# A change to a kernel

A Trainium2 kernel in raw Bass. Each change is traced through the code before it is run; then its result is given, and at the end why.

## The inputs

From the reference program:

~~~python
D_MODEL = 1024
BATCH = 1
SEQ = 256
DEPTH = 1
A_HEADS = 8
A_HEAD_DIM = 128
IDX_HEADS = 8
IDX_DIM = 64
TOPK_MAX = 256
Q_BLOCK = 128
REL_BUCKETS = 32
REL_MAX_DIST = 128
B_HEADS = 8
B_HEAD_DIM = D_MODEL // B_HEADS
B_CHUNK = 64
C_HEADS = 4
C_QK_DIM = 256
C_V_DIM = 512
C_CHUNK = 128
N_GROUPS = 4
EXPERTS_PER_GROUP = 8
N_EXPERTS = N_GROUPS * EXPERTS_PER_GROUP
EXPERT_TOPK = 2
D_EXPERT = 512
EPS = 1e-6
A_WIDTH = A_HEADS * A_HEAD_DIM
B_WIDTH = B_HEADS * B_HEAD_DIM
C_QK_WIDTH = C_HEADS * C_QK_DIM
C_V_WIDTH = C_HEADS * C_V_DIM
IN_SPLITS = (A_WIDTH, A_WIDTH, A_WIDTH, IDX_HEADS * IDX_DIM, IDX_DIM, IDX_HEADS,
             B_WIDTH, B_WIDTH, B_WIDTH, B_WIDTH,
             C_QK_WIDTH, C_QK_WIDTH, C_V_WIDTH, C_V_WIDTH,
             D_MODEL, D_MODEL, D_MODEL)
N_IN = sum(IN_SPLITS)
DEPTH_2 = 2
N_A = DEPTH_2 // 2
N_B = DEPTH_2 - N_A
D_FF = ((8 * D_MODEL // 3 + 127) // 128) * 128
FFN_RES_SCALE = 0.5
D_A = 2 * D_MODEL
CHUNK = 128
SGU_GROUPS = 8
def setup_inputs(seed=0):
    out = dict(first_inputs(seed))
    for name, value in second_inputs(seed + 1).items():
        if name != "x":
            out[name + "_2"] = value
    return out
def setup_inputs(seed=0):
    import zlib
    import numpy as np
    out = dict(_drawn_inputs(seed))
    spreads = {}
    factors = {'norm2_g': 2.765,
     'hgrn_norm_g': 4.145,
     'router_group_b': 64.0,
     'router_expert_b': 8.0,
     'ffn_norm_2': 3.866,
     'mix_norm_2': 3.916,
     'a_ln_g_2': 33.074,
     'a_ln_b_2': 32.238,
     'a_b_s_2': 4.81,
     'kv_norm_2': 20.349,
     'final_norm_2': 8.328}
    for name, (base, spread) in spreads.items():
        noise = np.random.default_rng([zlib.crc32(name.encode()), seed]).standard_normal(out[name].shape)
        drawn = base * np.exp(spread * noise) if base else spread * noise
        out[name] = jnp.asarray(drawn.astype(out[name].dtype))
    for name, factor in factors.items():
        out[name] = (out[name] * factor).astype(out[name].dtype)
    return out
~~~

## The kernel

This version passes the check below. Parts that the changes do not touch are left out, as marked.

~~~python
from contextlib import ExitStack
import numpy as np
import concourse.bass as bass
from concourse import mybir
F32 = mybir.dt.float32
F32R = mybir.dt.float32r
U32 = mybir.dt.uint32
I32 = mybir.dt.int32
ALU = mybir.AluOpType
ACT = mybir.ActivationFunctionType
AX = mybir.AxisListType.X
NR = 5
# ... lines 13 to 16 left out
BIG = 1e30
# ... lines 18 to 22 left out
C_ID, C_ONE, C_J, C_SU, C_SL, C_UI, C_IOTA, C_CM = range(0, 1024, 128)
C_LV = 1024
# ... lines 25 to 38 left out
class Waits:
    def __init__(self, e, at, dry):
        self.e, self.at, self.dry, self.past = e, at, dry, {}
    def wait_ge(self, *key):
        if key not in self.at:
            assert self.dry, key
            return
        s, v = self.at[key]
        if self.past.get(id(s), 0) < v:
            self.past[id(s)] = v
# ... lines 49 to 55 stand in the diff
        for b in list(self.gens):
            for _ in range(b[1]):
                if next(b[0], "end") == "end":
                    self.gens.remove(b)
                    break
    def join(self):
        while self.gens:
            if next(self.gens[0][0], "end") == "end":
                self.gens.pop(0)
# ... lines 65 to 67 left out
        self.succ, self.final, self.raw, self.after = None, None, None, None
        if prev:
            prev.succ = self
class Piece:
    def __init__(self, seq, load, view, n, ada=None, **info):
        self.seq, self.load, self.view, self.n, self.ada = seq, load, view, n, ada
        self.j = len(seq)
        self.g, self.k, self.m, self.b = [info.get(q) for q in "gkmb"]
        self.end, self.name, self.kind = info.get("end", False), info.get("name"), info.get("kind")
        self.width = info.get("width", 512)
        self.after = None
        load.final = self
        seq.append(self)
# ... lines 81 to 90 left out
def build(nc, a, out, scr):
    with ExitStack() as ctx:
        base = (nc.sbuf_base + 31) // 32 * 32
        placed = [0]
        def mem(off, n):
            placed[0] += 1
            return nc.alloc_sbuf_tensor_at(f"m{placed[0]}", [128, n], F32, offset=base + 4 * off)[:, :]
        def hl(offh, offl, n):
            return rv(v256(mem(offh, n))), rv(v256(mem(offl, n)))
        bank = [ctx.enter_context(nc.psum_tensor(f"bank{i}", [128, 512], F32)) for i in range(8)]
        signals, at, prefix = {}, {}, [""]
        def then_inc(ins, name, *keys, by=1):
            name = prefix[0] + name
            if name not in signals:
                signals[name] = Signal(ctx.enter_context(nc.semaphore(name)))
            s = signals[name]
            s.n += by
            for k in keys:
                at[k] = (s, s.n)
            ins.then_inc(s.sem, by)
# ... lines 111 to 114 left out
        VT = mem(22144, 128)
# ... lines 116 to 133 left out
        def K(c, n=128):
            return KC[:, c:c + n]
# ... lines 136 to 141 left out
        plan, G = [], {}
        tails, counts = {}, {}
        loads, XL, OL = [], {}, {}
        def load(dst, src, slot=None, release=None):
            if slot is None:
                kind, n = "raw", NR
                c = counts.get(kind, 0)
                counts[kind] = c + 1
                slot = (kind, c % n)
            ld = Load(len(loads), slot, tails.get(slot), dst, src, release)
            ld.raw = slots[slot]
            tails[slot] = ld
            loads.append(ld)
            return ld
        def plan_gemm1(name, W, kc, col0, ncols, width=512):
# ... lines 157 to 169 left out
        def plan_gemm2(name, W, kc, cols, evenodd=False):
# ... lines 171 to 189 left out
        def expert_src(e, s):
            W = a[("expert_w_gate", "expert_w_up", "expert_w_down")[s // 2]][0, e]
# ... lines 192 to 280 left out
        plan_gemm1("so", a["a_w_out_2"][0], 16, 0, 1024)
        plan_ffn(1)
        plan_ffn(2)
        wkv = a["w_kv_2"]
# ... lines 285 to 294 stand in the diff
            p.before = None
            if p.ada is None:
                p.slot = s % NH
                p.H, p.L = hs[p.slot][:, 0:p.n], ls[p.slot][:, 0:p.n]
# ... lines 299 to 303 left out
        def skey(p, what):
            return (what, p.j)
# ... lines 306 to 356 left out
        ST = rv(mem(26912, 2048)).rearrange("p (q n) -> p q n", q=NQ)
# ... lines 358 to 364 left out
        osg, ohg, oT = [[mem(39456 + 1024 * i + 512 * t, 512) for t in range(2)] for i in range(3)]
        oD, oG, of = mem(21504, 256), mem(21760, 64), osg[0]
# ... lines 367 to 369 left out
        class Norm:
            def __init__(self, name, gain, src, ready, oT=35360, row=None):
                self.name, self.gain, self.src, self.ready = name, gain, src, ready
                self.sq, self.ss, self.half = tiny(4), tiny(2), tiny(2)
                self.T = hl(oT, oT + 2048, 2048)
                self.row = row is not None and mem(row, 256)
        def gain_of(o):
            return lambda c: VT[:, o + c:o + c + 1]
        def halves(what, *head):
            return [[(what, *head, t, q) for t in range(2)] for q in range(2)]
        xt = [x[:, t, :] for t in range(2)]
# ... lines 381 to 387 stand in the diff
        kvT = hl(39456, 41504, 2048)
        fbuf = []
        for n in range(4):
            o = 24864 if n else 39456
            fbuf.append([rv(v256(mem(o + 512 * i, 512))) for i in range(4)] + [mem(o + 2048, 512), mem(o + 2560, 512)])
        zu, zv = mem(24864, 4096), mem(28960, 4096)
# ... lines 394 to 402 stand in the diff
            z_at[0] += n
# ... lines 404 to 419 left out
        def heads(head):
            gens, h = [], 0
            while h < 8 or gens:
                if h < 8 and len(gens) < 5:
                    gens.append(head(h))
                    h += 1
# ... lines 426 to 442 stand in the diff
            had = dict(w.past)
# ... lines 444 to 452 left out
        def tensor(e, w):
            ticks = Ticks()
            holder, turn = {}, {"m": 0, "s": 0}
            def take(which, *key):
                if which in turn:
                    i = 4 * (which == "s") + turn[which] % 4
                    turn[which] += 1
                else:
                    i = which
                if i in holder:
                    w.wait_ge("taken", holder[i])
                holder[i] = key
                where_is[key] = i
                return bank[i]
            def full(ins, *key):
                then_inc(ins, f"full{where_is[key]}", ("full", key))
            def used(ins, p, *keys):
                then_inc(ins, "used", skey(p, "used"),
                         *[("full", k) for k in keys])
            def three(o, s, m, first, last, skip=False):
                e.matmul(o, s[0], m[0], start=first, stop=False, skip_group_check=skip)
                e.matmul(o, s[0], m[1], start=False, stop=False, skip_group_check=skip)
                return e.matmul(o, s[1], m[0], start=False, stop=last, skip_group_check=skip)
# ... lines 476 to 483 stand in the diff
            def gemm1(name, X, ready, at=None):
                o = {}
                for p in walk(name):
                    if at and (p.g, p.k) in at:
                        enter(*at[p.g, p.k])
                    w.wait_ge(*skey(p, "L"))
                    for i in range(p.m):
                        k = p.k + i
                        w.wait_ge(*ready(k))
                        for t in range(2):
                            if k == 0:
                                o[t] = take("m", name, p.g, t)
                            rows = slice(128 * t, 128 * t + 128)
# ... lines 497 to 503 stand in the diff
                    if p.k == 0:
                        if kc > 8:
# ... lines 506 to 512 stand in the diff
                        w.wait_ge(*ready(k))
                        ins = three(o[p.b][:, c:c + 256], parts(p, 128 * i, 128), (X[0][:, k, :], X[1][:, k, :]),
                                    k == 0, k == kc - 1)
                    used(ins, p, *([(name, p.g, p.b) if kc > 8 else (name, p.g)] if p.end else []))
            def turn_pair(key, src, c, D=None):
                b = take("s", *key)
                for i in range(4):
# ... lines 520 to 523 left out
                    else:
                        w.wait_ge(("f2" if key[0] == "kv" else key[0]) + "D", i % 2)
# ... lines 526 to 532 left out
            def ada(g, q):
                for p in walk(("ada", g, q)):
# ... lines 535 to 545 left out
                    if g in (6, 7, 8, 9):
                        b = take("s", "adap", g)
                        half = 64 * (g % 2)
# ... lines 549 to 958 left out
            def enter(N, part):
                for t in range(2):
                    w.wait_ge(*N.ready[part][t])
                for cp in (2 * part, 2 * part + 1):
                    b = take("m", N.name, cp)
                    for i in range(4):
                        c = 2 * cp + i // 2
                        ins = e.transpose(b[:, 128 * i:128 * i + 128], N.src[i % 2][:, 128 * c:128 * c + 128], K(C_ID))
                    full(ins, N.name, cp)
            def row(N):
                b = take("s", "row", N.name)
                for t in range(2):
                    w.wait_ge(N.name + "D", t)
                    ins = e.matmul(b[:, 128 * t:128 * t + 128], K(C_ONE), nD[:, 128 * t:128 * t + 128], start=True, stop=True)
                full(ins, "row", N.name)
# ... lines 974 to 1038 left out
            def mix():
                for _ in range(9):
                    yield
                for n in range(10):
# ... lines 1043 to 1050 left out
                        full(ins, "mix", n)
                    if n >= 2:
# ... lines 1053 to 1099 stand in the diff
            w.wait_ge("ident")
            b = take("m", "c")
            full(e.transpose(b[:, 0:8], vv2[0:8, :], K(C_ID)[0:8, 0:8]), "c")
# ... lines 1103 to 1108 left out
            w.wait_ge("rows", 0)
# ... lines 1110 to 1117 left out
            w.wait_ge("rows", 1)
# ... lines 1119 to 1127 left out
            for p in walk("ik"):
                w.wait_ge(*skey(p, "L"))
# ... lines 1130 to 1133 left out
            for p in walk("iw"):
                w.wait_ge(*skey(p, "L"))
                for t in range(2):
                    b = take("m", "iw", t)
                    rows = slice(128 * t, 128 * t + 128)
# ... lines 1139 to 1169 left out
            def m1_ready(k):
# ... lines 1171 to 1184 left out
            for p in walk("kk"):
                w.wait_ge(*skey(p, "L"))
                if p.g in (1, 2):
                    enter(nm[1], p.g - 1)
                b = take("m", "kk2", p.g)
                for k in range(8):
# ... lines 1191 to 1205 stand in the diff
            split = [0]
            def inc(ins, what, *keys):
                then_inc(ins, "act_" + what, *keys)
            def taken(ins, *key, also=()):
                then_inc(ins, f"bank{where_is[key]}_act", ("taken", key), *also)
            def got(*key):
                w.wait_ge("full", key)
                return bank[where_is[key]]
            def ahead(p):
                ahead_to(reach(p))
            def ahead_to(n):
                while split[0] < n:
                    q = plan[split[0]]
                    split[0] += 1
                    if q.ada is None:
                        w.wait_ge("ld", q.load.n)
                        if q.before:
                            w.wait_ge(*skey(q.before, "used"))
                        if q.after:
                            w.wait_ge(*q.after)
                        inc(e.activation(rv(fit(q.H, q.view.shape)), q.view, ACT.Copy), "h", skey(q, "H"))
            def walk(name):
# ... lines 1228 to 1235 stand in the diff
                    if p.end and ev:
                        ev(p)
            def copier(dst, ntot=None, scale=None, key=None):
# ... lines 1239 to 1263 left out
            def turned_high(name, T, cp, gain=None):
# ... lines 1265 to 1268 left out
                else:
                    for q in range(2):
                        inc(e.activation(T[0][:, 2 * cp + q, :], b[:, 256 * q:256 * q + 256], ACT.Copy,
                                         scale=gain(2 * cp + q)), "turn", (name + "H", cp))
# ... lines 1273 to 1488 left out
            def entered(N, part, keep=False):
                high(N, part, keep)
                for t in range(2):
                    square(N, t, part)
                if part:
                    mean_root(N)
# ... lines 1495 to 1537 left out
            def sgu_norm():
# ... lines 1539 to 1548 left out
                for _ in range(9):
                    yield
# ... lines 1551 to 1583 stand in the diff
                then_inc(e.dma_start(vv0[o:o + n, :], ap.rearrange("(r n) -> r n", n=128)), "rows_in0", ("rows", 0), by=16)
# ... lines 1585 to 1593 left out
            then_inc(e.dma_start(vv3[9:17, :], a["final_norm_g"].rearrange("(r n) -> r n", n=128)), "rows_in1", ("rows", 1),
# ... lines 1595 to 1614 left out
            first = [p.j for p in G["first"]]
# ... lines 1616 to 1740 left out
            ffn(1, nf[2])
            ffn(2, keep=True)
            for p in walk("kk"):
# ... lines 1744 to 1764 stand in the diff
            then_inc(e.dma_start(out[0, 128:256, :], x[:, 1, :]), "out1", ("out_done", 1), by=16)
        acc_free = {7: ("full", ("ada", 6)), 9: ("full", ("ada", 8)), 5: ("full", ("ada", 4)), 11: ("full", ("ada", 10)),
                    6: ("oaL", 1), 8: ("full", ("co", 3, 1)), 10: ("bs", "B", 3)}
        def vector(e, w):
            ticks = Ticks()
            split = [0]
            links = [0]
            def inc(ins, what, *keys):
                then_inc(ins, "dve_" + what, *keys)
            def taken(ins, *key, also=()):
                then_inc(ins, f"bank{where_is[key]}_dve", ("taken", key), *also)
            def got(*key):
                w.wait_ge("full", key)
                return bank[where_is[key]]
            def then(ins):
                links[0] += 1
                then_inc(ins, "dve_chain", ("chain", links[0]))
                w.wait_ge("chain", links[0])
            def ahead(p):
                ahead_to(reach(p))
            def ahead_to(n):
                while split[0] < n:
# ... lines 1787 to 1791 left out
                    w.wait_ge(*skey(q, "H"))
                    if q.before:
                        w.wait_ge(*skey(q.before, "used"))
                    inc(e.tensor_tensor(rv(fit(q.L, q.view.shape)), q.view, fit(q.H, q.view.shape), ALU.subtract), "l",
                        skey(q, "L"))
            def modulation(p):
                g, q = p.ada
                n = mine.get((g, q), 4)
                w.wait_ge("ld", p.load.n)
                w.wait_ge("cs")
                for k in range(n):
# ... lines 1803 to 1810 left out
                    inc(ins, "ada", ("adak", g, q, k), *([("ada", g, q), skey(p, "L")] if k == n - 1 else []))
            def walk(name):
# ... lines 1813 to 1820 stand in the diff
                    if p.end and ev:
                        ev(p)
            def run_ada(g, q):
                for p in walk(("ada", g, q)):
# ... lines 1825 to 1827 left out
                    kind, half = g // 2, g % 2
# ... lines 1829 to 1856 left out
            def turned_low(name, T, cp, gain=None):
                b = got(name, cp)
                w.wait_ge(name + "H", cp)
                if gain is None:
                    H, L = [z.rearrange("p c n -> p (c n)")[:, 512 * cp:512 * cp + 512] for z in T]
# ... lines 1862 to 1869 left out
            def split_low(name, T, src):
                for i in range(2):
                    w.wait_ge(name + "H", i)
                    H, L = [z.rearrange("p c n -> p (c n)")[:, 1024 * i:1024 * i + 1024] for z in T]
# ... lines 1874 to 1914 left out
                def masked(hf, li):
                    for t in range(2):
                        b = got("hgl", hf, li, t)
                        w.wait_ge("taken", ("hgl", hf, li - 1, t) if li else ("hgd", hf, t))
                        mk = K(C_LV + 128 * li).bitcast(U32).unsqueeze(1).to_broadcast([128, 4, 128])
                        taken(e.copy_predicated(hgA[:, :, 128 * t:128 * t + 128], mk,
                                                b[:, :].rearrange("p (g n) -> p g n", g=4)), "hgl", hf, li, t)
# ... lines 1922 to 2048 left out
                        taken(e.tensor_tensor(rt["bias"], b[:, 0:36], rB, ALU.add), "rbias")
            def mg_low(j):
                w.wait_ge("mgH", j)
                o = slice(512 * j, 512 * j + 512)
                H, L = [z.rearrange("p c n -> p (c n)")[:, o] for z in mgT]
# ... lines 2054 to 2279 left out
            def entered(N, part, keep=False):
                low(N, part, keep)
                if part:
                    factor(N)
                    then(e.reciprocal(N.ss, N.ss))
                    at[(N.name + "rec",)] = at.get(("chain", links[0]))
                    if N.row:
                        factor_out(N)
            def row(N):
                b = got("row", N.name)
                taken(e.tensor_copy(N.row, b[:, 0:256]), "row", N.name, also=[(N.name + "row",)])
                w.wait_ge(N.name + "row")
            def ffn(n, then_=None, keep=False, enters=None):
# ... lines 2293 to 2303 left out
                def ev_up(c):
# ... lines 2305 to 2311 left out
                    H, L = [z.rearrange("p c n -> p (c n)") for z in fb[2 * (c % 2):2 * (c % 2) + 2]]
# ... lines 2313 to 2346 left out
            def sgu_norm():
# ... lines 2348 to 2358 left out
                for half in range(2):
                    for i in range(2):
                        v = zv[:, 2048 * i + 1024 * half:2048 * i + 1024 * half + 1024]
                        o = slice(1024 * half, 1024 * half + 1024)
                        w.wait_ge("vc", i, half)
                        inc(e.tensor_tensor(v, v, lng[:, o], ALU.mult), "sgu", ("vg", i, half))
                        yield
                        w.wait_ge("vg", i, half)
# ... lines 2367 to 2380 left out
            def ev_add(key):
                def ev(p):
                    for t in range(2):
                        b = got(p.name, p.g, t)
# ... lines 2385 to 2425 stand in the diff
                o, v = where[g // 2] + 4 * (g % 2), 4 * g
                taken(e.tensor_tensor(cols[:, o:o + 4], b[:, 0:512:128], VT[:, v:v + 4], ALU.add), "ada", g, also=[("cols", g)])
            def gains(half):
                w.wait_ge("cols", 2 + half)
# ... lines 2430 to 2442 left out
            def h_low(cp):
                w.wait_ge("hG", cp)
                w.wait_ge("hH", cp)
                H, L = [z.rearrange("p c n -> p (c n)")[:, 512 * cp:512 * cp + 512] for z in hT]
                inc(e.tensor_tensor(L, n1G, H.bitcast(F32), ALU.subtract), "turn", ("h", cp))
# ... lines 2448 to 2456 left out
            taken(e.tensor_copy(VT[:, 0:56], b[:, 0:56]), "rows", 0)
            w.wait_ge("taken", ("rows", 0))
# ... lines 2459 to 2470 left out
            taken(e.tensor_copy(V2[:, 8:25], b[:, 128:145]), "rows", 1, also=[("vt",)])
# ... lines 2472 to 2583 left out
            for p in walk("so"):
                if (p.g, p.k) == (1, 8):
                    entered(nf[1], 0)
                if p.end:
                    ev_add("xsg")(p)
# ... lines 2589 to 2598 stand in the diff
                      also=[("kk2", p.g)])
            for p in walk("kk"):
# ... lines 2601 to 2608 stand in the diff
                    taken(e.scalar_tensor_tensor(out=v256(qq[:, 512 * i:512 * i + 512]), in0=v256(b[:, :]), scalar=0.125,
# ... lines 2610 to 2626 stand in the diff
            ticks = Ticks()
            def inc(ins, what, *keys):
                then_inc(ins, "pool_" + what, *keys)
            def run(name, ev=None):
# ... lines 2631 to 2638 stand in the diff
                def begin(hf):
# ... lines 2640 to 2645 left out
                    w.wait_ge("kk")
                    inc(e.tensor_copy(K_, bk[:, 1024 * hf:1024 * hf + 1024]), "hgrn", ("hgK", hf))
                def level(hf, li):
# ... lines 2649 to 2651 left out
                    Pv, Sv, Kv, kv = [z.rearrange("p (n two h) -> p n two h", two=2, h=h)
# ... lines 2653 to 2703 left out
            def branch(name):
                for i in range(4):
# ... lines 2706 to 2710 left out
                        inc(e.tensor_tensor(m, m, gs[name][:, o:o + n], ALU.add), "mg", ("mg", name, i, b), ("bs", name, i))
# ... lines 2712 to 2733 stand in the diff
            w.wait_ge("h", 3)
            ticks.spawn(hgrn())
# ... lines 2736 to 2751 left out
            for dst, src in ((rW[:, :, 0:4], a["router_group_w"][0].rearrange("(k p) n -> p k n", p=128)),
                             (rW[:, :, 4:36], a["router_expert_w"][0].rearrange("(k p) n -> p k n", p=128)),
                             (rB[:, 0:4], a["router_group_b"][0].partition_broadcast(128)),
                             (rB[:, 4:36], a["router_expert_b"][0].partition_broadcast(128))):
# ... lines 2756 to 2769 stand in the diff
            def fetch(ld):
                if ld.prev:
                    w.wait_ge(*(ld.prev.release or skey(ld.prev.final, "L")))
                then_inc(e.dma_start(ld.dst(ld.raw), ld.src), f"ld_{ld.slot[0]}{ld.slot[1]}", ("ld", ld.n), by=16)
# ... lines 2774 to 2780 left out
            def run(*names):
                for name in names:
                    for p in G[name]:
                        ahead(p)
            def first(kind, n):
                return next(ld for ld in loads if ld.slot == (kind, n))
            def branch(name):
                for i in range(4):
# ... lines 2789 to 2791 left out
                    if g in (4, 10) and q:
                        kind = g // 2
                        if kind == 2:
                            w.wait_ge(*skey(G["Aw3"][-1], "used"))
# ... lines 2796 to 2844 left out
            for q in range(NQ):
                for s in range(6):
                    if (q, s) == (NQ - 1, 3):
                        when(e, w, overflow)
                    if (q, s) == (NQ - 1, 5):
                        for ld in XL["set", q, s]:
                            w.wait_ge(*ld.prev.release)
                        for i in range(2):
                            for ld in XL["set", q, s]:
                                o = slice(1024 * i, 1024 * i + 1024)
                                then_inc(e.dma_start(ld.raw[:, o], ld.src[:, o]), f"ld_last{i}{ld.slot[0]}{ld.slot[1]}",
# ... lines 2856 to 2877 left out
            for n in (1, 2):
                for c in range(12):
                    if c < 11:
# ... lines 2881 to 2887 stand in the diff
                if c < 11:
# ... lines 2889 to 2900 left out
        block = ctx.enter_context(nc.Block())
# ... lines 2902 to 2905 left out
def constants():
    p, j = np.arange(128)[:, None], np.arange(128)[None, :]
    f = lambda z: np.broadcast_to(z, (128, 128)).astype(np.float32)
    parts = [f(p == j), f(1.0), f(p + j == 127), f(p < j), f(p > j), f(p <= j), f(j), f(np.where(j <= p, 0.0, -BIG))]
# ... lines 2910 to 2922 left out
    return np.ascontiguousarray(np.concatenate(parts, axis=1).astype(np.float32))
# ... lines 2924 to 2950 left out
~~~

## The check

Each version is built for the chip and then run in the instruction-level simulator with its race detector on. The run must end, and the outputs must be finite and agree with the reference within bounds. A version can fail by a data race, a semaphore race, a deadlock, NaN or inf, wrong values, a read of memory that it has not written, or a refusal by the build. The simulator fills memory that was never written with NaN and refuses most reads of bytes that still belong to an earlier tile. The race detector takes semaphore waits and drains, with what follows from them, as order. Queue order serves between TensorE's matmuls and transposes, except in the row-tile case below; on another engine it does not order a compute instruction's write after an earlier compute instruction's read, whatever the distance. It also counts as data races, when nothing orders them, two engines on one PSUM bank and 32-partition quadrant, reads included; two matmuls from different row tiles of one tiling mode into one bank and quadrant; and two Pool instructions in which different Q7 cores both read or both write the same 16 partitions, the cores being counted from each operand's start partition. A wait on an engine's compute instruction covers its earlier compute instructions. Most reads of SBUF or PSUM bytes last written under another tensor's name are refused, padding included.

## Change 1, to the kernel above

~~~diff
--- before.py
+++ after.py
@@ -49,7 +49,7 @@
             self.e.wait_ge(s.sem, v)
 class Ticks:
     def __init__(self):
-        self.gens, self.ended, self.all = [], set(), False
+        self.gens = []
     def spawn(self, gen, rate=1):
         self.gens.append([gen, rate])
     def tick(self):
@@ -285,10 +285,19 @@
         ld = load(lambda r: r.rearrange("p (k n) -> p k n", n=256), wkv[:, 0:256].rearrange("(k p) n -> p k n", p=128))
         G["kk"] = [Piece(plan, ld, ld.raw.rearrange("p (k n) -> p k n", n=256)[:, :, 64 * j:64 * j + 64]
                          .unsqueeze(2).to_broadcast([128, 8, 2, 64]), 1024, g=j) for j in range(4)]
-        plan_gemm1("vv", wkv, 8, 256, 256, width=256)
         for i in range(4):
+            if i == 3:
+                plan_gemm1("vv", wkv, 8, 256, 256, width=256)
             plan_gemm2(f"q{i}", a["b_w_q_2"][0], 8, [256 * i])
-        plan_gemm1("bo", a["b_w_o_2"][0], 8, 0, 1024)
+        G["bo"] = []
+        for half in range(2):
+            two = [load(lambda r: r[:, 0:2048].rearrange("p (k n) -> p k n", n=512),
+                        a["b_w_o_2"][0][512 * half:512 * half + 512, 512 * g:512 * g + 512]
+                        .rearrange("(k p) n -> p k n", p=128)) for g in range(2)]
+            for q in range(2):
+                for g in range(2):
+                    G["bo"].append(Piece(plan, two[g], two[g].raw[:, 1024 * q:1024 * q + 1024], 1024, name="bo", g=g,
+                                         k=4 * half + 2 * q, m=2, end=half == 1 and q == 1))
         plan_ffn(3)
         s, had = 0, [None] * NH
         for p in plan:
@@ -381,7 +390,7 @@
         nf = [Norm("f0", lambda c: fgain[:, c:c + 1], y, halves("y", NQ - 1), row=21504),
               Norm("f1", gain_of(72), xt, halves("xsg"), row=21760),
               Norm("f2", gain_of(80), xt, halves("xe", 1), row=21504),
-              Norm("f3", gain_of(88), xt, halves("xb"), oT=39456, row=21504)]
+              Norm("f3", gain_of(88), xt, halves("xb"), row=21504)]
         nm = [Norm("m0", gain_of(96), xt, halves("xe", 0)),
               Norm("m1", gain_of(104), xt, halves("xe", 2), row=21760)]
         r1 = tiny(2)
@@ -394,9 +403,10 @@
         wsr, ws = mem(43552, 1024), mem(47664, 1024)
         lng, lnb = mem(48688, 2048), mem(50736, 2048)
         sT = hl(39456, 43552, 4096)
-        kk, vv, qq, mk3 = mem(27936, 1024), mem(28960, 512), mem(29472, 2048), mem(31520, 384)
-        osT = hl(35360, 37408, 2048)
-        so_ = [43552 + 1536 * i for i in range(6)] + [31904, 33440, 24864, 26400, 39456, 40992]
+        kk, vv, qq = mem(27936, 1024), mem(28960, 512), mem(29472, 2048)
+        gone, SLI = mem(20736, 768), mem(22016, 128)
+        osT = hl(39456, 41504, 2048)
+        so_ = [43552 + 1536 * i for i in range(6)] + [31904, 33440, 24864, 26400, 35360, 36896]
         sbuf = [[mem(o, 1536) for o in so_[3 * j:3 * j + 3]] for j in range(4)]
         z_at = [0]
         def tmp(n):
@@ -426,17 +436,6 @@
                 for g in list(gens):
                     if next(g, "end") == "end":
                         gens.remove(g)
-                yield
-        def batches(one, ticks):
-            gens, tick, started = {}, 0, 0
-            while started < 4 or gens:
-                if started < 4 and tick >= started and f"q{started}" in ticks.ended and (started < 2 or ticks.all):
-                    gens[started] = one(started)
-                    started += 1
-                for j in list(gens):
-                    if next(gens[j], "end") == "end":
-                        del gens[j]
-                tick += 1
                 yield
         def when(e, w, body):
             w.wait_ge("gi")
@@ -476,8 +475,6 @@
             def walk(name):
                 for p in G[name]:
                     yield p
-                    if p.end:
-                        ticks.ended.add(p.name)
                     ticks.tick()
             def parts(p, o, n):
                 return rv(p.H)[:, o:o + n], rv(p.L)[:, o:o + n]
@@ -497,7 +494,7 @@
                             ins = three(o[t][:, 0:p.width], (X[0][:, k, rows], X[1][:, k, rows]),
                                         parts(p, i * p.width, p.width), k == 0, p.end and i == p.m - 1)
                     used(ins, p, *([(name, p.g, t) for t in range(2)] if p.end else []))
-            def gemm2(name, X, ready, kc=8):
+            def gemm2(name, X, ready, kc=8, at="m"):
                 o = {}
                 for p in walk(name):
                     w.wait_ge(*skey(p, "L"))
@@ -506,7 +503,7 @@
                             if p.b == 0:
                                 o = {b: take("m", name, p.g, b) for b in range(2)}
                         elif p.b == 0:
-                            o[0] = o[1] = take("m", name, p.g)
+                            o[0] = o[1] = take(at, name, p.g)
                     c = 0 if kc > 8 else 256 * p.b
                     for i in range(8):
                         k = p.k + i
@@ -1053,47 +1050,84 @@
                         w.wait_ge("taken", ("mix", n - 2))
                         turn_pair(("sT", n - 2), zu.rearrange("p (t n) -> p t n", t=2), 2 * n - 4)
                     yield
-            def sb_batch(j):
-                l_, t_, z_ = sbuf[j]
-                def L(z, h):
-                    return z[:, 384 * h:384 * h + 384]
-                for h in range(4):
-                    r = slice(64 * (h % 2), 64 * (h % 2) + 64)
-                    c = 256 * ((4 * j + h) // 2)
+            def stick():
+                def logits(j):
                     w.wait_ge("qq", j)
                     w.wait_ge("kk2", 3)
-                    b = take("s", "sz", j, h)
-                    k_ = kk[r, 256 * j:256 * j + 256]
-                    e.matmul(b[:, 0:256], k_[:, 0:128], qq[r, c:c + 256], start=True, stop=True)
-                    full(e.matmul(b[:, 256:384], k_[:, 128:256], qq[r, c + 128:c + 256], start=True, stop=True), "sz", j, h)
-                    if h == 1:
-                        yield
-                yield
-                yield
-                yield
-                for h in range(4):
-                    sp = L(t_, h)
-                    b = take("s", "sc", j, h)
-                    w.wait_ge("ssp", j, h)
-                    e.matmul(b[:, 0:256], K(C_SL), sp[:, 0:256], start=True, stop=False)
-                    e.matmul(b[:, 128:256], K(C_ONE), sp[:, 256:384], start=False, stop=True)
-                    full(e.matmul(b[:, 256:384], K(C_SL), sp[:, 256:384], start=True, stop=True), "sc", j, h)
-                    if h == 1:
-                        yield
-                yield
-                yield
-                yield
-                for h in range(4):
-                    if h % 2 == 0:
-                        b = take("s", "sbo", j, h // 2)
-                    o = slice(64 * (h % 2), 64 * (h % 2) + 64)
-                    w.wait_ge("sa", j, h)
+                    b = [take(4 + i, "sz", j, i) for i in range(3)]
+                    for u in range(3):
+                        for h in range(4):
+                            r = slice(64 * (h % 2), 64 * (h % 2) + 64)
+                            c = 256 * ((4 * j + h) // 2) + (0, 128, 128)[u]
+                            k_ = kk[r, 256 * j + 128 * (u // 2):256 * j + 128 * (u // 2) + 128]
+                            n = 3 * h + u
+                            ins = e.matmul(b[n // 4][:, 128 * (n % 4):128 * (n % 4) + 128], k_, qq[r, c:c + 128], start=True,
+                                           stop=True, skip_group_check=True)
+                    then_inc(ins, "stick", *[("full", ("sz", j, i)) for i in range(3)])
+                def sums(j, first):
+                    b = [take(first + i, "sc", j, i) for i in range(3)]
+                    sp = sbuf[j][1]
+                    for h in range(4):
+                        w.wait_ge("ssp", j, h // 2)
+                        for u in range(3):
+                            n = 3 * h + u
+                            o = b[n // 4][:, 128 * (n % 4):128 * (n % 4) + 128]
+                            ins = e.matmul(o, SLI, sp[:, 128 * n:128 * n + 128], start=True, stop=u != 1, skip_group_check=True)
+                            if u == 1:
+                                ins = e.matmul(o, K(C_ONE), sp[:, 128 * n + 128:128 * n + 256], start=False, stop=True,
+                                               skip_group_check=True)
+                            if n % 4 == 3:
+                                full(ins, "sc", j, n // 4)
+                def values(j):
+                    b = take(7, "sbo", j)
+                    w.wait_ge("sa", j)
                     w.wait_ge("vv", 1)
                     v = [vv[:, 256 * i + 64 * j:256 * i + 64 * j + 64] for i in range(2)]
-                    e.matmul(b[o, 0:256], v[0], L(l_, h)[:, 0:256], start=True, stop=False)
-                    ins = e.matmul(b[o, 128:256], v[1], L(l_, h)[:, 256:384], start=False, stop=True)
-                    if h % 2:
-                        full(ins, "sbo", j, h // 2)
+                    for h in range(4):
+                        o, c = slice(64 * (h % 2), 64 * (h % 2) + 64), 256 * (h // 2)
+                        l_ = sbuf[j][0][:, 384 * h:384 * h + 384]
+                        e.matmul(b[o, c:c + 256], v[0], l_[:, 0:256], start=True, stop=False, skip_group_check=True)
+                        ins = e.matmul(b[o, c + 128:c + 256], v[1], l_[:, 256:384], start=False, stop=True,
+                                       skip_group_check=True)
+                    full(ins, "sbo", j)
+                for step in range(15):
+                    if step == 0:
+                        row(nm[1])
+                    if step in (5, 7, 9, 12):
+                        j = (5, 7, 9, 12).index(step)
+                        sums(j, 4 if j > 1 else 0)
+                    if step in (8, 10, 12, 14):
+                        values(step // 2 - 4)
+                    if step in (2, 4, 6, 10):
+                        logits((2, 4, 6, 10).index(step))
+                    yield
+            def values_in():
+                b = take(7, "vv", 0)
+                for p in walk("vv"):
+                    w.wait_ge(*skey(p, "L"))
+                    for i in range(4):
+                        k = p.k + i
+                        w.wait_ge("kv", k // 2)
+                        for t in range(2):
+                            rows = slice(128 * t, 128 * t + 128)
+                            ins = three(b[:, 256 * t:256 * t + 256], (kvT[0][:, k, rows], kvT[1][:, k, rows]),
+                                        parts(p, 256 * i, 256), k == 0 and t == 0, k == 7, True)
+                    used(ins, p, *([("vv", 0)] if p.end else []))
+            def attention_out():
+                o = {}
+                for p in walk("bo"):
+                    w.wait_ge(*skey(p, "L"))
+                    for i in range(2):
+                        k = p.k + i
+                        w.wait_ge("osT", k // 2)
+                        for t in range(2):
+                            if k == 0:
+                                o[p.g, t] = take((3, 0, 1, 2)[2 * p.g + t], "bo", p.g, t)
+                            rows = slice(128 * t, 128 * t + 128)
+                            ins = three(o[p.g, t][:, :], (osT[0][:, k, rows], osT[1][:, k, rows]), parts(p, 512 * i, 512),
+                                        k == 0, k == 7)
+                    used(ins, p, *([("bo", p.g, t) for t in range(2)] if p.end else []))
+                turn["m"] = 3
             def h_ready(k):
                 return ("h", k // 2)
             w.wait_ge("c")
@@ -1191,15 +1225,14 @@
                     w.wait_ge("kv", k // 2)
                     ins = three(b[:, 0:256], parts(p, 128 * k, 128), (kvT[0][:, k, :], kvT[1][:, k, :]), k == 0, k == 7)
                 used(ins, p, ("kk2", p.g))
-            gemm1("vv", kvT, lambda k: ("kv", k // 2))
-            row(nm[1])
+            ticks.spawn(stick())
             for i in range(4):
-                gemm2(f"q{i}", nm[1].T, m1_ready)
-                if i == 0:
-                    ticks.spawn(batches(sb_batch, ticks))
-            ticks.all = True
+                if i == 3:
+                    values_in()
+                gemm2(f"q{i}", nm[1].T, m1_ready, at=(3, 7, 3, 3)[i])
+            attention_out()
             ticks.join()
-            gemm1("bo", osT, lambda k: ("osT", k // 2), {(1, 4): (nf[3], 0)})
+            enter(nf[3], 0)
             ffn(3)
         def scalar(e, w):
             ticks = Ticks()
@@ -1228,8 +1261,6 @@
                 for p in G[name]:
                     ahead(p)
                     yield p
-                    if p.end:
-                        ticks.ended.add(p.name)
                     ticks.tick()
             def run(name, ev=None):
                 for p in walk(name):
@@ -1551,33 +1582,35 @@
                 for cp in range(8):
                     turned_high("sT", sT, cp)
                     yield
-            def sb_batch(j):
-                l_, t_, z_ = sbuf[j]
-                def L(z, h):
-                    return z[:, 384 * h:384 * h + 384]
-                for h in range(4):
-                    b = got("sz", j, h)
-                    taken(e.activation(L(z_, h), b[:, 0:384], ACT.Copy), "sz", j, h, also=[("szz", j, h)])
-                    if h == 1:
-                        yield
-                yield
-                w.wait_ge("sbt", j, 3)
-                inc(e.activation(l_, t_, ACT.Exp), "sb", ("sbe", j))
-                w.wait_ge("sbe", j)
-                inc(e.activation(l_, l_, ACT.Ln, bias=1.0), "sb", ("sbl", j))
-                yield
-                yield
-                yield
-                yield
-                w.wait_ge("taken", ("sc", j, 3))
-                inc(e.activation(l_, z_, ACT.Exp), "sb", ("sba", j))
-                yield
-                yield
-                for h in range(4):
-                    if h % 2:
-                        b = got("sbo", j, h // 2)
-                        w.wait_ge(*skey(G["q3"][-1], "used"))
-                        inc(e.activation(osT[0][:, 2 * j + h // 2, :], b[:, 0:256], ACT.Copy), "sb", ("osH", 2 * j + h // 2))
+            def stick():
+                def shares(j):
+                    l_, t_, z_ = sbuf[j]
+                    w.wait_ge("szz", j, 2)
+                    inc(e.activation(l_, z_, ACT.Abs), "sb", ("sbt", j))
+                    w.wait_ge("sbt", j)
+                    inc(e.activation(l_, l_, ACT.Exp, scale=-1.0), "sb", ("sbe", j))
+                def logarithm(j):
+                    l_ = sbuf[j][0]
+                    w.wait_ge("sbe", j)
+                    inc(e.activation(l_, l_, ACT.Ln, bias=1.0), "sb", ("sbl", j))
+                def weights(j):
+                    l_, t_, z_ = sbuf[j]
+                    w.wait_ge("szc", j, 2)
+                    inc(e.activation(l_, z_, ACT.Exp), "sb", ("sa", j))
+                def out_high(j):
+                    b = got("sbo", j)
+                    inc(e.activation(osT[0].rearrange("p c n -> p (c n)")[:, 512 * j:512 * j + 512], b[:, :], ACT.Copy), "sb",
+                        ("osH", j))
+                for step in range(16):
+                    if step in (9, 11, 13, 15):
+                        out_high((step - 9) // 2)
+                    if step in (6, 8, 10, 13):
+                        weights((6, 8, 10, 13).index(step))
+                    if step in (3, 5, 7, 11):
+                        shares((3, 5, 7, 11).index(step))
+                    if step in (4, 6, 8, 11):
+                        logarithm((4, 6, 8, 11).index(step))
+                    yield
             then_inc(e.dma_start(KC[:, 0:256], a["consts"][:, 0:256]), "id_in", ("ident",), by=16)
             o = 0
             for ap, n in ((a["ada_b"][0], 48), (a["norm1_g"][0], 8)):
@@ -1744,21 +1777,19 @@
                 if p.g in (1, 2):
                     entered(nm[1], p.g - 1)
             def ev_vv(p):
+                b = got("vv", 0)
                 for t in range(2):
-                    b = got("vv", 0, t)
                     o = 256 * t
-                    taken(e.activation(vv[:, o:o + 256], b[:, 0:256], ACT.Copy, scale=nf[2].ss[:, t:t + 1]), "vv", 0, t,
-                          also=[("vv", t)])
-            run("vv", ev_vv)
+                    ins = e.activation(vv[:, o:o + 256], b[:, o:o + 256], ACT.Copy, scale=nf[2].ss[:, t:t + 1])
+                taken(ins, "vv", 0, also=[("vv", 1)])
+            ticks.spawn(stick())
             for i in range(4):
+                if i == 3:
+                    run("vv", ev_vv)
                 run(f"q{i}")
-                if i == 0:
-                    ticks.spawn(batches(sb_batch, ticks))
-            ticks.all = True
+            run("bo")
             ticks.join()
-            for p in walk("bo"):
-                if (p.g, p.k) == (1, 4):
-                    entered(nf[3], 0)
+            entered(nf[3], 0)
             ffn(3)
             squares("end", fj, sse, x, [[("xe", 3, t, i) for i in range(2)] for t in range(2)])
             w.wait_ge("out", 1)
@@ -1813,8 +1844,6 @@
                 for p in G[name]:
                     ahead(p)
                     yield p
-                    if p.end:
-                        ticks.ended.add(p.name)
                     ticks.tick()
             def run(name, ev=None):
                 for p in walk(name):
@@ -2385,41 +2414,45 @@
                         o = x[:, t, 512 * p.g:512 * p.g + 512]
                         taken(e.tensor_tensor(o, o, b[:, :], ALU.add), p.name, p.g, t, also=[(key, t, p.g)])
                 return ev
-            def sb_batch(j):
-                l_, t_, z_ = sbuf[j]
-                def L(z, h):
-                    return z[:, 384 * h:384 * h + 384]
-                for h in range(4):
-                    w.wait_ge("szz", j, h)
-                    inc(e.scalar_tensor_tensor(out=L(t_, h), in0=L(z_, h), scalar=-1.0, in1=L(z_, h), op0=ALU.mult,
-                                               op1=ALU.min), "sb", ("sbt", j, h))
-                    if h == 1:
-                        yield
-                yield
-                yield
-                w.wait_ge("sbl", j)
-                then(e.scalar_tensor_tensor(out=l_, in0=z_, scalar=0.0, in1=l_, op0=ALU.max, op1=ALU.add))
-                at[("sbsp", j)] = at.get(("chain", links[0]))
-                for h in (0, 2):
-                    inc(e.tensor_tensor(L(t_, h), L(l_, h), mk3, ALU.mult), "sb", ("ssp", j, h))
-                then(e.tensor_tensor(z_, z_, l_, ALU.subtract))
-                yield
-                for h in range(4):
-                    b = got("sc", j, h)
-                    taken(e.tensor_tensor(L(z_, h), L(z_, h), b[:, 0:384], ALU.subtract), "sc", j, h)
-                    if h == 1:
-                        yield
-                yield
-                yield
-                w.wait_ge("sba", j)
-                for h in (0, 2):
-                    inc(e.tensor_tensor(L(l_, h), L(l_, h), mk3, ALU.mult), "sb", ("sa", j, h))
-                yield
-                for c in (2 * j, 2 * j + 1):
-                    b = got("sbo", j, c % 2)
-                    w.wait_ge("osH", c)
-                    taken(e.tensor_tensor(osT[1][:, c, :], b[:, 0:256], osT[0][:, c, :].bitcast(F32), ALU.subtract),
-                          "sbo", j, c % 2, also=[("osL", c)] + ([("osT", c // 2)] if c % 2 else []))
+            def stick():
+                def masked(j):
+                    z_ = sbuf[j][2]
+                    for i in range(3):
+                        b = got("sz", j, i)
+                        w.wait_ge("mk")
+                        taken(e.tensor_tensor(z_[:, 512 * i:512 * i + 512], b[:, :], gone[:, 128 * i:128 * i + 512], ALU.add), "sz",
+                              j, i, also=[("szz", j, i)])
+                def softplus(j):
+                    l_, t_, z_ = sbuf[j]
+                    w.wait_ge("sbl", j)
+                    w.wait_ge("szz", j, 2)
+                    for q in range(2):
+                        o = slice(768 * q, 768 * q + 768)
+                        inc(e.scalar_tensor_tensor(out=t_[:, o], in0=z_[:, o], scalar=0.0, in1=l_[:, o], op0=ALU.max,
+                                                   op1=ALU.add), "sb", ("ssp", j, q))
+                def less(j):
+                    z_ = sbuf[j][2]
+                    for i in range(3):
+                        b = got("sc", j, i)
+                        o = slice(512 * i, 512 * i + 512)
+                        taken(e.tensor_tensor(z_[:, o], z_[:, o], b[:, :], ALU.subtract), "sc", j, i, also=[("szc", j, i)])
+                def out_low(j):
+                    b = got("sbo", j)
+                    w.wait_ge("osH", j)
+                    H, L = [z.rearrange("p c n -> p (c n)")[:, 512 * j:512 * j + 512] for z in osT]
+                    taken(e.tensor_tensor(L, b[:, :], H.bitcast(F32), ALU.subtract), "sbo", j, also=[("osT", j)])
+                for step in range(16):
+                    if step == 0:
+                        row(nm[1])
+                    if step in (5, 7, 9, 12):
+                        softplus((5, 7, 9, 12).index(step))
+                    if step in (6, 8, 10, 13):
+                        less((6, 8, 10, 13).index(step))
+                    if step in (9, 11, 13, 15):
+                        out_low((step - 9) // 2)
+                    if step in (3, 5, 7, 11):
+                        masked((3, 5, 7, 11).index(step))
+                    yield
             first = [p.j for p in G["first"]]
             def columns(g):
                 b = got("ada", g)
@@ -2589,10 +2622,9 @@
             ticks.join()
             ffn(1, nf[2])
             ffn(2, keep=True)
-            e.tensor_copy(mk3[:, 0:128], K(C_SU))
-            e.tensor_copy(mk3[:, 128:256], K(C_ONE))
-            inc(e.tensor_copy(mk3[:, 256:384], K(C_SU)), "sb", ("mk",))
-            w.wait_ge("mk")
+            for i, c in enumerate((C_SU, C_ONE, C_SU) * 2):
+                e.tensor_scalar(gone[:, 128 * i:128 * i + 128], K(c), -1.0, BIG, ALU.add, ALU.mult)
+            inc(e.tensor_tensor(SLI, K(C_SL), K(C_ID), ALU.add), "sb", ("mk",))
             def ev_kk(p):
                 b = got("kk2", p.g)
                 taken(e.tensor_tensor(kk[:, 256 * p.g:256 * p.g + 256], b[:, 0:256], nf[2].row, ALU.mult), "kk2", p.g,
@@ -2601,8 +2633,6 @@
                 if p.g in (1, 2):
                     entered(nm[1], p.g - 1)
                 ev_kk(p)
-            run("vv")
-            row(nm[1])
             def ev_q(i):
                 def ev(p):
                     b = got(p.name, 0)
@@ -2610,17 +2640,16 @@
                                                  in1=nm[1].row.unsqueeze(1).to_broadcast([128, 2, 256]), op0=ALU.mult,
                                                  op1=ALU.mult), p.name, 0, also=[("qq", i)])
                 return ev
+            ticks.spawn(stick())
             for i in range(4):
+                if i == 3:
+                    run("vv")
                 run(f"q{i}", ev_q(i))
-                if i == 0:
-                    ticks.spawn(batches(sb_batch, ticks))
-            ticks.all = True
-            ticks.join()
             for p in walk("bo"):
-                if (p.g, p.k) == (1, 4):
-                    entered(nf[3], 0)
                 if p.end:
                     ev_add("xb")(p)
+            ticks.join()
+            entered(nf[3], 0)
             ffn(3)
             final("end", sse, [x[:, i, :] for i in range(2)], fg[1], "out")
         def gpsimd(e, w):
@@ -2631,8 +2660,6 @@
                 for p in G[name]:
                     if p.end and ev:
                         ev(p)
-                    if p.end:
-                        ticks.ended.add(p.name)
                     ticks.tick()
             def hgrn():
                 S_, Q_, K_, E_ = hg
@@ -2712,22 +2739,6 @@
                     run(f"{name}g{i}")
                     run(f"{name}w{i}", ev_out if name != "A" else None)
                     run(("ada", *adas[name][i]))
-            def sb_batch(j):
-                l_, t_, z_ = sbuf[j]
-                def L(z, h):
-                    return z[:, 384 * h:384 * h + 384]
-                for _ in range(3):
-                    yield
-                w.wait_ge("sbsp", j)
-                w.wait_ge("mk")
-                for h in (1, 3):
-                    inc(e.tensor_tensor(L(t_, h), L(l_, h), mk3, ALU.mult), "sb", ("ssp", j, h))
-                for _ in range(4):
-                    yield
-                w.wait_ge("sba", j)
-                for h in (1, 3):
-                    inc(e.tensor_tensor(L(l_, h), L(l_, h), mk3, ALU.mult), "sb", ("sa", j, h))
-                yield
             e.memset(eps[:, 0:1], EPS)
             inc(e.memset(eps[:, 1:2], LN_EPS), "eps", ("eps",))
             w.wait_ge("consts")
@@ -2756,14 +2767,6 @@
                 then_inc(e.dma_start(dst, src), "router_in", ("router",), by=16)
             branch("C")
             when(e, w, lambda: w.wait_ge("ov_y"))
-            run("kk")
-            run("vv")
-            for i in range(4):
-                run(f"q{i}")
-                if i == 0:
-                    ticks.spawn(batches(sb_batch, ticks))
-            ticks.all = True
-            ticks.join()
         def sync(e, w):
             split = [0]
             fetched = set()
@@ -2881,7 +2884,7 @@
                         run(f"f{n}g{c}", f"f{n}u{c}")
                     if c:
                         run(f"f{n}o{c - 1}")
-            run("kk", "vv", "q0", "q1", "q2", "q3", "bo")
+            run("kk", "q0", "q1", "q2", "vv", "q3", "bo")
             w.wait_ge("xb", 1, 1)
             then_inc(e.dma_start(fg[1], a["final_norm_2"].partition_broadcast(128)), "fg_in1", ("fg", "out"), by=16)
             for c in range(12):
~~~

### Trace

1. Hunks, in order.
 - Ticks loses `ended` and `all`; every `ticks.ended.add` goes too.
 - Plan: "vv" moves between q2 and q3. "bo" becomes 8 pieces over 4 loads, in order half, q, g.
 - nf[3] takes the default oT=35360. osT moves to 39456/41504. The last two buffers of `so_` become 35360, 36896. mk3 goes; `gone` at 20736 (768) and `SLI` at 22016 (128) arrive.
 - `batches` goes. gemm2 gets `at`, a fixed bank. Tensor gets `stick`, `values_in`, `attention_out`.
 - Scalar, vector: `sb_batch` becomes `stick`. Pool: `sb_batch` and its tail of runs go. Sync: order "q2","vv","q3".

2. Space of the moved buffers, in words. `gone` is 20736–21504, and nm/nf rows start at 21504: disjoint. Rows: f3 at 21504–21760, m1 at 21760–22016. `SLI` is 22016–22144, and VT starts at 22144. These fit exactly. Who held 20736–21504 and 22016–22144 before is left out. Bytes are written under the new names first (`e.tensor_scalar(gone...)`, `SLI`). Router or norm users that end before "kk" cannot be checked.

3. `so_` as words: 43552, 45088, 46624 (j=0); 48160, 49696, 51232 (j=1, ends 52768); 31904, 33440, 24864 (j=2); 26400, 35360, 36896 (j=3). j=2 z_ is 24864–26400, j=3 l_ 26400–27936, and kk begins at 27936. j=2 t_ ends 34976. j=3 t_ is 35360–36896 and z_ 36896–38432. qq is 29472–31520. All are disjoint. osT covers 39456–43552, up to sbuf[0].

4. 35360–39456 is the operand T of nm[1] (default oT), read by q0..q3. Does batch 3 write t_ or z_ while q3 still reads nm[1].T? `masked(3)` writes z_ at 36896–38432, after `got("sz",3,i)`. Tensor emits `logits(3)` with `w.wait_ge("qq", 3)`, and qq 3 is evacuated from `("full",("q3",0))`, the last q3 matmul. So z_(3) follows q3's last read through the chain q3 full → vector qq → Tensor wait → sz full. t_(3) follows sbl(3), later still. l_ at 26400 does not lie in nm[1].T. This closes.

5. osT at 39456–43552 is kvT, read by kk and vv. `out_high(j)` waits `got("sbo", j)`. `values(j)` waits `w.wait_ge("vv", 1)`, whose signal follows `full ("vv",0)`, after the last vv matmul; kk is earlier on the same engine. Also kvT's writers have finished. This closes. The f-buffer fbuf[0] at 39456 serves ffn n=0 only; ffn(3) uses 24864–27936, namely sbuf[2] z_ and sbuf[3] l_, whose last reads are before sbo(3) full, and osT(3) before bo. nf[3].T at 35360–39456: written in `entered(nf[3],0)` after the xb evacuation, after bo, which needs osT 3; t_(3), z_(3) reads precede that. The waits run through Tensor's enter. This closes.

6. When do ticks occur? Tensor: spawn after kk, then the pieces of q0, q1, q2, vv, q3, bo. `walk` yields p, then ticks once the consumer asks for the next piece. Piece counts: in `gemm2`, p.b with 256 columns, kc 8 and parts of 128 per k over i in range(8): 8·128 = 1024 words, so each piece holds p.b half of 256 columns. So each q has 2 pieces: 8 in all for four q. vv at width 256, 4 k a piece (`for i in range(4)`): 2 pieces. bo: 8. Ticks: q0 1,2; q1 3,4; q2 5,6; vv 7,8; q3 9,10; bo 11–18. Step s runs at tick s+1.

7. Tensor steps: step 0 (after q0 piece 1): row(nm[1]). Step 1 after q0 ends. Step 2 (after q1 piece 1): logits(0), needs qq 0. Step 4 (after q2 piece 1): logits(1). Step 5 (after q2 piece 2): sums(0). Step 6 (after vv piece 1): logits(2). Step 7 (after vv piece 2): sums(1). Step 8 (after q3 piece 1): values(0). Step 9 (q3 piece 2): sums(2). Step 10 (after bo piece 1): logits(3), values(1); step 12 (bo piece 3): sums(3), values(2); step 14 (bo piece 5): values(3).
 bo pieces: 1 (h0 q0 g0, k 0,1, needs osT 0), 2 (g1, same), 3, 4 (q1: k 2,3, needs osT 1), 5, 6 (k 4,5: osT 2), 7, 8 (k 6,7: osT 3). Piece 5 needs osT 2, from values(2) at step 12 after piece 3: ahead. Piece 7 needs values(3) after piece 5: ahead. Piece 3 needs values(1) after piece 1: ahead. Piece 1 needs values(0) after q3 piece 1: ahead.

8. Vector side by program order, with the q evacuation `ev(p)`. Is it before or after the tick? The printed tail is `for p in walk: … if p.end and ev: ev(p)`, so the evacuation comes first, then the tick of that piece. Vector also walks q, vv, q, bo: same tick numbering.
 Step 0: row(nm[1]) in vector after q0 piece 1; ev_q(0) at piece 2, using nm[1].row. Good.
 Vector step 3 (after q1 piece 2, ev_q(1) done): masked(0), waits sz 0, Tensor step 2. Step 5 (q2 end): softplus(0), masked(1). Softplus(0) waits sbl 0: scalar step 4. Tensor step 4 logits(1) waits qq 1, done at vector tick 4. Step 6 less(0) waits sc 0 (Tensor step 5, needs ssp 0 from vector step 5). Step 7: softplus(1), masked(2); logits(2) at Tensor step 6 needs qq 2, from vector before tick 6. Step 9: out_low(0), softplus(2), after ev_q(3); Tensor step 8 values(0). Step 10: less(2), Tensor step 9. Step 11: out_low(1), masked(3); logits(3) at Tensor step 10 needs qq 3, done before vector tick 10. Step 12 softplus(3), step 13 less(3) with sums(3) at Tensor 12 and out_low(2); step 15 out_low(3).

9. Splits in `ahead`: the vector makes L only in program order up to reach(p); scalar likewise. Could an `ahead` wait for "used" of a piece beyond Tensor's reach, closing a cycle? Reach is left out. Pieces take slots s % NH in plan order, and `q.before` is the previous owner. For a tick at vector after piece p, splits are at most reach(p), presumably within NH. Vector at step 5 waits on Tensor's sums(0)? No, on Tensor step 4 and scalar step 4: Tensor has passed only q2 piece 1. Before vector's tick 6 its ahead covers later pieces, whose `before` lies NH back. The old code had the same lag between engines in `batches`, with vector waiting on Tensor's steps of the same tick. New cross-lag here: vector step 9 out_low(0) needs Tensor step 8, a lag of one tick forward, so no engine waits for a later step. Tensor step 10 values(1) needs sa(1), scalar step 8, needing szc(1) at vector step 8. Tensor step 8 values(0) needs scalar step 6 and vv 1, evacuated in scalar after vv piece 2, before scalar tick 8. Fine.

10. Within-step orders on scalar: step 11 out_high(1), shares(3), logarithm(3): shares(3) waits szz 3 from vector step 11, whose order is out_low(1) first, waiting osH 1 from scalar step 11's first item, then masked(3). No cycle. Step 13: out_high(2) then weights(3), waiting szc 3 from vector step 13, whose less(3) precedes out_low(2). No cycle. Vector step 5: softplus(0) waits sbl 0 at scalar step 4; then masked(1). Scalar step 5 shares(1) waits masked(1). Scalar step 6: weights(0) waits less(0), vector 6; logarithm(1). Vector 7 softplus(1) needs scalar 6. Scalar step 8 weights(1) then logarithm(2); vector step 8 less(1) needs Tensor 7 sums(1), needing ssp(1) at vector 7. Vector step 9 softplus(2) needs scalar 8. Vector 10 less(2) needs Tensor 9 sums(2). Scalar 10 weights(2). Vector 12 softplus(3) needs scalar 11. All descend.

11. Banks. take(i) for integer i waits the former holder's "taken". logits uses 4,5,6; sums(0), sums(1) use 0,1,2; sums(2), sums(3) use 4,5,6; values 7; q uses 3,7,3,3; vv uses 7; bo uses 3,0,1,2.
 Row in step 0: take("s"), bank 4–7 by turn["s"], between q0 pieces. If it were bank 7, q1's take(7) waits its taken; vector takes it at step 0, before q1. If bank 4–6, logits(0) waits. Fine.
 Step 4 logits(1) takes 4–6: waits taken sz 0, vector step 3. Step 6 logits(2) waits vector step 5. Step 7 sums(1) waits taken sc 0 (vector 6). vv take(7) waits q1 taken. values(0) take(7) waits taken vv. Step 9 sums(2) takes 4–6: waits taken sz 2 (vector 7). Step 10 logits(3) takes 4–6: Tensor order at step 10 is values(1) then logits(3); it waits taken sc 2, at vector step 10, which needs only Tensor 9. values(1) waits taken sbo 0 at vector step 9. sums(3) on 4–6 waits sz 3 (vector 11). values(2) at 12 waits taken sbo 1 (vector 11). values(3) at 14 waits vector 13.
 bo: piece 1 takes banks 3,0: 3 held by q3 (taken by ev_q(3)); 0 by sc(1,0), taken vector 8. Piece 2 takes 1,2. Held to bo's end; steps 10–14 use only 4–7. Good. `turn["m"] = 3`: enter then takes bank 3, held by ("bo",0,0), evacuated by ev_add at piece 7. Good.

12. Does scalar take anything that also reads a bank another engine reads? `out_high` reads bank 7, and `out_low` waits osH first. vv: two activations, `taken` on the last. sz only by vector. Does a wait on the last cover the first? The check says so.

13. PSUM flags. logits: 12 blocks, each start=True, stop=True, no accumulation open. But row tiles: `r` alternates partitions 0–63 and 64–127 with h, so consecutive h use different row tiles, K=64. Do two row tiles write one bank × quadrant? Block n=3h+u, bank n//4. The loop is `for u` outside, `for h` inside: u=0 gives n=0 (bank 4, rows 0–63), 3 (bank 4, rows 64–127), 6 (bank 5, rows 0–63), 9 (bank 6, rows 64–127). n=0 and n=3 both write bank 4, all 128 partitions, with different row tiles, back to back, no wait. The stationary spans 128 columns and 64 rows, so the tile is 64 rows at position 0 then 64.

14. Does anything order them? Only queue order. The Trainium skill's PSUM page says different row tiles cannot access the same bank at once and software must synchronise them; the check counts two such matmuls into one bank and quadrant as a race, queue order excepted there. In the old code each head took its own bank from the rotating "s" set, both matmuls of one head sharing r, so no bank mixed row tiles. Now bank 4 holds n=0,1,2 (h=0) and n=3 (h=1); bank 5 holds n=4,5 (h=1), 6,7 (h=2); bank 6 n=8 (h=2), 9–11 (h=3). Each bank mixes row tiles. No `wait_ge` stands between; `then_inc(ins, ...)` is on the last one only. Is the fp32 matmul at K=64 perhaps not row tiled? Its operands start at partition 64 with 64 rows, so the tile position follows those partitions.

15. Remaining places. values: K=128 with outputs in 64-partition column halves: column tiles in one row tile, allowed; start flags in one half's bank: h=0 columns 0–256, then h=2 start=True on the same half clears h=0's bits, but h=0's group is complete. sums: u=1 start opens, then accumulates at once on the same block. vv: start only on the first, `k == 0 and t == 0`; t=1's columns find bits clear and overwrite. `gone`: (1−1)·BIG = 0 for allowed, −1·BIG for forbidden; |z| = 1e30 stays finite, exp(−1e30)=0, max(z,0)=0, z−sum = −1e30, exp gives 0. SLI adds the diagonal, so z minus inclusive softplus sum matches z−sp−exclusive. `e.tensor_scalar` on `gone` is waited through the later "mk" signal.

16. Weighing: buffers, step order, banks and values close. The row-tile mix in `logits` is met first, at step 2, on every build, because nothing separates n=0 from n=3 in bank 4. The forecast is a PSUM data race between the two TensorE matmuls of heads 0 and 1 in the first logits.

Verdict before the run: it fails with a data race (chance of passing: 12 in 100).

### Result

The version failed with a data race.

~~~text
PsumBankConflict: PSUM bank conflict (core 0): PE WRITE(bank4) and the earlier PE WRITE(bank4) both use PSUM bank 4, partitions 0-31, and nothing orders them: the earlier instruction is PE instruction #9833 and engine PE is only synchronized with PE instructions through #9808. PSUM collision: two Tensor Engine matmuls from different row tiles (stationary operands at SBUF partitions 0 and 64, tiling mode 64x128) write the same PSUM bank quadrant (partitions 0-127 and 0-127) without ordering. The PE array runs different row tiles of one tiling mode concurrently; on trn2 this is NRT error 1004 (PSUM_COLLISION) at 4 or more fp32 columns per matmul and silently wrong sums at 1-2 columns.
Prior Instruction I-14832 :  PE Matmult wait:S[bank5_dve]>=49 out=[dt.float32@bank4_set:[[512, 128], [1, 128]]] in=[dt.float32@m215_263_set:[[2048, 64], [1, 128]], dt.float32@m213_261_set:[[1024, 64], [1, 128]]] start_tensor_calc=True stop_tensor_calc=True tile_size=(64, 128) tile_position=(0, 0) 
Current Instruction I-14833 :  PE Matmult out=[dt.float32@bank4_set+384:[[512, 128], [1, 128]]] in=[dt.float32@m215_263_set+131072:[[2048, 64], [1, 128]], dt.float32@m213_261_set+65536:[[1024, 64], [1, 128]]] start_tensor_calc=True stop_tensor_calc=True tile_size=(64, 128) tile_position=(64, 0) 
~~~

## Trying a fix

Steps 13 and 14 found this fault. I-14832 is block n=0 of head 0, operands at partition 0; I-14833 is n=3 of head 1, at partition 64, output +384 in bank 4. No completion wait separates them, as PE #9833 against #9808 shows.

~~~diff
--- before.py
+++ after.py
@@ -1056,12 +1056,16 @@
                     w.wait_ge("kk2", 3)
                     b = [take(4 + i, "sz", j, i) for i in range(3)]
-                    for u in range(3):
-                        for h in range(4):
-                            r = slice(64 * (h % 2), 64 * (h % 2) + 64)
-                            c = 256 * ((4 * j + h) // 2) + (0, 128, 128)[u]
-                            k_ = kk[r, 256 * j + 128 * (u // 2):256 * j + 128 * (u // 2) + 128]
-                            n = 3 * h + u
-                            ins = e.matmul(b[n // 4][:, 128 * (n % 4):128 * (n % 4) + 128], k_, qq[r, c:c + 128], start=True,
-                                           stop=True, skip_group_check=True)
+                    for odd in range(2):
+                        for u in range(3):
+                            for h in (odd, odd + 2):
+                                r = slice(64 * odd, 64 * odd + 64)
+                                c = 256 * ((4 * j + h) // 2) + (0, 128, 128)[u]
+                                k_ = kk[r, 256 * j + 128 * (u // 2):256 * j + 128 * (u // 2) + 128]
+                                n = 3 * h + u
+                                ins = e.matmul(b[n // 4][:, 128 * (n % 4):128 * (n % 4) + 128], k_, qq[r, c:c + 128],
+                                               start=True, stop=True, skip_group_check=True)
+                        if odd == 0:
+                            then_inc(ins, "stick", ("stick_even", j))
+                            w.wait_ge("stick_even", j)
                     then_inc(ins, "stick", *[("full", ("sz", j, i)) for i in range(3)])
                 def sums(j, first):
~~~

Six even-head matmuls now complete before the six odd-head ones start, so one wait per batch orders the row tiles in banks 4, 5 and 6. Block positions and the final signal stay. The semaphore `stick` gets two increments per batch, both from TensorE in order, and the wait needs only matmuls already issued, so it adds no cycle. What remains is a fault hidden behind the first, likely in left-out splitting or in the reused words of `gone` and `SLI`. Chance of passing: 76 in 100.

The patched version passed the check.

The run confirms the wait between even and odd heads; the patched version was not run on a chip. The patch cures the fault: within a batch every bank changes row tile once, after a completion, and from one use of a bank to the next `take` waits for its evacuation. It gives up all overlap of the two row tiles within `logits`, also between different banks, such as n=0 with n=9. `sums` and `values` need no such wait. The forecast's likely hidden fault in left-out lines was a guess; none showed.

## Why change 1 failed

The deciding rule is in the Trainium skill's PSUM page and in the check: TensorE queue order does not serialise different row tiles of one tiling mode on one bank and quadrant. Before the change each head took its own bank, and both its matmuls used the same `r`; a bank passed to another head only after `take` had waited for its evacuation. At 128 columns the page's measured result is error 1004, so the fault is real on the chip too.

The trace in hindsight. Steps 13 and 14 decided it, and both hold. Recounted: banks 4, 5 and 6 hold heads 0,0,0,1, then 1,1,2,2, then 2,3,3,3, so one wait per batch, placed between the even and the odd heads, serves all three.

Step 2 left the earlier owners of `gone` and `SLI` open, step 6 inferred the piece counts of q and vv, whose planning code is left out, from the loops that consume them, and step 9 presumed what `reach` does. The failing run stopped at the first logits; the patched version keeps those lines, and its run clears them for the simulator only.

To carry over. When blocks from operands at different start partitions (0 and 64) are packed into shared PSUM banks, list bank and row tile for each matmul; two different row tiles of one tiling mode in one bank and quadrant need a completion wait or an explicit drain between them, since TensorE queue order is not enough.
